# A change to a kernel

A Trainium2 kernel in raw Bass for eight cores. Each change is traced through the code before it is run; then its result is given, and at the end why.

## The inputs

From the reference program:

~~~python
D_MODEL = 1024
BATCH = 1
SEQ = 1024
DEPTH = 1
HEAD_DIM = D_MODEL // 16
ATTN_HEADS = 8
ATTN_KV_HEADS = 2
ATTN_GROUP = ATTN_HEADS // ATTN_KV_HEADS
ATTN_WIDTH = ATTN_HEADS * HEAD_DIM
KV_WIDTH = ATTN_KV_HEADS * HEAD_DIM
WINDOW = 128
BLOCK = 128
ROPE_THETA = 10000.0
POOL_WINDOWS = (2, 4, 8, 16)
POOL_GROUPS = 4
POOL_WIDTH = D_MODEL - ATTN_WIDTH
POOL_CH = POOL_WIDTH // POOL_GROUPS
MIX_WIDTH = ATTN_WIDTH + POOL_WIDTH
IN_WIDTH = ATTN_WIDTH + 2 * KV_WIDTH + POOL_WIDTH
PEER_HEADS = 8
PEER_N_KEYS = 128
PEER_N_EXPERTS = PEER_N_KEYS * PEER_N_KEYS
PEER_TOPK = 16
PEER_QDIM = 256
PEER_HALF = PEER_QDIM // 2
PEER_CHUNK = 128
DEEPNORM_ALPHA = (2.0 * DEPTH) ** 0.25
DEEPNORM_BETA = (8.0 * DEPTH) ** -0.25
LN_EPS = 1e-5
kernel_name = "hybrid_swa_sink_pool_peer_deepnorm_adaln"
_drawn_inputs = setup_inputs
def setup_inputs(seed: int = 0) -> dict:
    key = jax.random.key(seed)
    ks = jax.random.split(key, 20)
    def nrm(k, shape, s):
        return jax.random.normal(k, shape, jnp.float32) * s
    col_scale = jnp.concatenate([
        jnp.ones((ATTN_WIDTH + KV_WIDTH,), jnp.float32),
        jnp.full((KV_WIDTH + POOL_WIDTH,), DEEPNORM_BETA, jnp.float32)])
    return {
        "x": nrm(ks[0], (BATCH, SEQ, D_MODEL), 1.0),
        "c": nrm(ks[1], (BATCH, D_MODEL), 1.0),
        "w_ada": nrm(ks[2], (DEPTH, D_MODEL, 6 * D_MODEL), 0.1 * D_MODEL ** -0.5),
        "b_ada": nrm(ks[3], (DEPTH, 6 * D_MODEL), 0.02),
        "w_in": nrm(ks[4], (DEPTH, D_MODEL, IN_WIDTH), D_MODEL ** -0.5) * col_scale,
        "attn_sinks": nrm(ks[5], (DEPTH, ATTN_HEADS), 1.0),
        "w_pool": nrm(ks[6], (DEPTH, POOL_GROUPS, POOL_CH, POOL_CH), POOL_CH ** -0.5),
        "pool_scale": 1.0 + nrm(ks[7], (DEPTH, POOL_WIDTH), 0.02),
        "w_out": nrm(ks[8], (DEPTH, MIX_WIDTH, D_MODEL), DEEPNORM_BETA * MIX_WIDTH ** -0.5),
        "ln1_g": 1.0 + nrm(ks[9], (DEPTH, D_MODEL), 0.02),
        "ln1_b": nrm(ks[10], (DEPTH, D_MODEL), 0.02),
        "w_pq": nrm(ks[11], (DEPTH, D_MODEL, PEER_HEADS * PEER_QDIM), D_MODEL ** -0.5),
        "peer_k1": nrm(ks[12], (DEPTH, PEER_N_KEYS, PEER_HALF), PEER_HALF ** -0.5),
        "peer_k2": nrm(ks[13], (DEPTH, PEER_N_KEYS, PEER_HALF), PEER_HALF ** -0.5),
        "peer_u": nrm(ks[14], (DEPTH, PEER_N_EXPERTS, D_MODEL), D_MODEL ** -0.5),
        "peer_v": nrm(ks[15], (DEPTH, PEER_N_EXPERTS, D_MODEL), DEEPNORM_BETA),
        "ln2_g": 1.0 + nrm(ks[16], (DEPTH, D_MODEL), 0.02),
        "ln2_b": nrm(ks[17], (DEPTH, D_MODEL), 0.02),
    }
def setup_inputs(seed=0):
    import zlib
    import numpy as np
    out = dict(_drawn_inputs(seed))
    spreads = {}
    factors = {'attn_sinks': 8.0, 'pool_scale': 3.447, 'ln2_g': 2.86, 'ln2_b': 2.874}
    for name, (base, spread) in spreads.items():
        noise = np.random.default_rng([zlib.crc32(name.encode()), seed]).standard_normal(out[name].shape)
        drawn = base * np.exp(spread * noise) if base else spread * noise
        out[name] = __import__('jax').numpy.asarray(drawn.astype(out[name].dtype))
    for name, factor in factors.items():
        out[name] = (out[name] * factor).astype(out[name].dtype)
    return out
~~~

## The kernel

This version passes the check below. Parts that the changes do not touch are left out, as marked.

~~~python
from contextlib import ExitStack
import concourse.bass as bass
from concourse import mybir
ALU = mybir.AluOpType
ACT = mybir.ActivationFunctionType
AX = mybir.AxisListType
F32 = mybir.dt.float32
U32 = mybir.dt.uint32
CORES = 8
P = 128
D = 1024
DC = D // P
NB = 512
HD = 64
HALF = HD // 2
HEADS, KV_HEADS = 8, 2
QW, KVW = HEADS * HD, KV_HEADS * HD
ROTATED = HEADS + KV_HEADS
POOLS = (2, 4, 8, 16)
PG = len(POOLS)
PW = D - QW
QKV_W = QW + 2 * KVW
IN_W = QKV_W + PW
PEER_HEADS, KEYS, TOPK = 8, 128, 16
HALF_Q = 128
STEPS = PEER_HEADS * TOPK
FIRST = 2
ALPHA = 2.0 ** 0.25
EPS = 1e-5
NEG = -1e30
LOWEST = -3.0e38
RECTS = ((0, 2, 16), (2, 5, 5), (5, 8, 2), (8, 16, 1))
CAND = sum((a1 - a0) * w for a0, a1, w in RECTS)
SHIFT1, SCALE1, GATE1, SHIFT2, SCALE2, GATE2 = range(6)
KIND_ORDER = (SCALE1, SHIFT1, GATE1, SCALE2, SHIFT2, GATE2)
PIECE_J = 2
PIECES = DC // PIECE_J
ROWS = ("ln1_g", "ln1_b", "ln2_g", "ln2_b", GATE1, SCALE2, SHIFT2, GATE2)
ROW = {name: n for n, name in enumerate(ROWS)}
C_IDENT = 0
C_COUNT = C_IDENT + P
C_WIDTH = C_COUNT + CAND
M_MASK = 0
M_BAND = M_MASK + 2 * P
M_COS = M_BAND + PG * 2 * P
M_SIN = M_COS + 2 * HALF
M_WIDTH = M_SIN + 2 * HALF
PREV, OWN = 0, 1
OUT_PARTS = (slice(0, 5 * P), slice(5 * P, D))
SLOT = 2 * D
TILE = P // 2
PAIRED = (PEER_HEADS - 1) * TOPK
FOLD_AT = PAIRED + 6
HOT = 16
PER_SLOT = 2
HOT_SLOTS = HOT // PER_SLOT
RING = 14
UP, PICK, DOWN, MOD = "up", "pick", "down", "modulation"
UP_AFTER = (7, 7, 13, 19, 23, 29, 33, 39)
DOWN_AFTER = tuple(k | 1 for k in range(101, 101 + 2 * HOT_SLOTS, 2))
MOD_AFTER = (91, 93, 95, 97)
GATE_AT = MOD_AFTER[-1] + 3
EARLY_ROUTES = 2
ROUTE_AFTER = dict(zip(range(EARLY_ROUTES, PEER_HEADS), (4, 12, 20, 28, 36, 44)))
SHARE_AFTER = {h: k + 4 for h, k in ROUTE_AFTER.items()}
HALVES_AFTER, TURN_AT, SPREAD_FROM = 50, 53, 55
PAIRS_BY_QUERY = {6: 2, 7: 2}
PICKS_BY_QUERY = 2 * sum(PAIRS_BY_QUERY.values())
SOFT_BY_QUERY = {3: 0, 5: 1}
GELU_AT = UP_AFTER[-1] + 3
BATCH, GROUP = 4, 32
BATCHES, GROUPS, PER_GROUP = P // BATCH, P // GROUP, GROUP // BATCH
ROW_BUFS = 6
WEIGHT_LAG = 3
COLD = float(KEYS * KEYS)
def ring_order():
    order = [(UP, n) for n, k in enumerate(UP_AFTER) if k < 0]
    for k in range(STEPS):
        order.append((PICK, k))
        order += [(UP, n) for n, after in enumerate(UP_AFTER) if after == k]
        order += [(DOWN, n) for n, after in enumerate(DOWN_AFTER) if after == k]
        order += [(MOD, n) for n, after in enumerate(MOD_AFTER) if after == k]
    return order
ORDER = ring_order()
TURN = {event: n for n, event in enumerate(ORDER)}
def arrived(turn):
    return 16 * sum({PICK: 1, MOD: 0}.get(ORDER[n][0], PER_SLOT) for n in range(turn % RING, turn + 1, RING))
def on_vector(kind, n):
    return kind in (SCALE1, SHIFT1, GATE1, SCALE2) or (kind == SHIFT2 and n < PIECES - 1)
def pieces_used(kind, n):
    order = [(k, m) for k in KIND_ORDER for m in range(PIECES) if on_vector(k, m) == on_vector(kind, n)]
    return order.index((kind, n)) + 1
class Chain:
    def __init__(self, eng, sem):
        self.eng, self.sem, self.n = eng, sem, 0
    def step(self, ins):
        ins.then_inc(self.sem, 1)
        self.n += 1
    def wait(self):
        self.eng.wait_ge(self.sem, self.n)
    def link(self, ins):
        self.step(ins)
        self.wait()
def build(nc, d):
    with ExitStack() as ctx:
        sb = lambda n, s, t=F32: ctx.enter_context(nc.sbuf_tensor(n, s, t))
        sem = lambda n: ctx.enter_context(nc.semaphore(n))
        early, win = sb("early", [P, 4 * SLOT]), sb("w_in_then_mix_then_wpq", [P, 5 * SLOT])
        wout, wada = sb("w_out_then_wpq", [P, 4 * SLOT]), sb("w_ada_pieces", [P, PIECES, PIECE_J, D])
        hT = early[:, 0:2048].rearrange("p (j t) -> p j t", j=DC)
        acc_a, acc_b, acc_c, acc_d = early[:, 2048:3072], early[:, 3072:4096], early[:, 6144:7168], early[:, 7168:8192]
        ln1 = early[:, 4096:6144].rearrange("p (a n) -> p a n", a=2)
        fold = early[:, 6144:8192].rearrange("p (a n) -> p a n", a=2)
        w_qkv, w_pin = (win[:, a:b].rearrange("p (j n) -> p j n", j=DC) for a, b in ((0, DC * QKV_W), (DC * QKV_W, DC * IN_W)))
        w_out = wout[:, :].rearrange("p (j n) -> p j n", j=DC)
        in_slot = [win[:, n * SLOT:(n + 1) * SLOT] for n in range(5)]
        out_slot = [wout[:, n * SLOT:(n + 1) * SLOT] for n in range(4)]
        ada_slot = [wada[:, n, :, :].rearrange("p j n -> p (j n)") for n in range(PIECES)]
        wpq = [s.rearrange("p (j n) -> p j n", j=DC) for s in (*ada_slot[0:3], *in_slot)]
        slots = [ada_slot[3], early[:, 3 * SLOT:4 * SLOT], *out_slot[0:2], *ada_slot[0:3], in_slot[0], *out_slot[2:4], *in_slot[1:5]]
        hot_w = early[:, 0:HOT * P].rearrange("p (c t) -> p c t", c=HOT)
        uT = early[:, HOT * P:HOT * P + 2 * D].rearrange("p (b j e) -> p b j e", b=2, j=DC)
        one_col = early[:, HOT * P:HOT * P + 2 * GROUP * HOT].rearrange("p (b t c) -> p b t c", b=2, t=GROUP)
        one_row = early[:, HOT * P + D:3 * SLOT].rearrange("p (b t e) -> p b t e", b=ROW_BUFS, t=BATCH)
        at = [0]
        def mix_buffer(width):
            at[0] += width
            return win[:, at[0] - width:at[0]]
        s_all = mix_buffer(HEADS * 2 * P).rearrange("p (h k) -> p h k", h=HEADS)
# ... lines 130 to 134 left out
        pT = mix_buffer(HEADS * 2 * P).rearrange("p (n t) -> p n t", t=P)
        mixT = mix_buffer(D).rearrange("p (j t) -> p j t", j=DC)
        pooledT = mix_buffer(PW)
        v = sb("v", [P, 2, KVW])
        const, mix_const = sb("const", [P, C_WIDTH]), sb("mix_const", [P, M_WIDTH])
        ident, count = const[:, C_IDENT:C_IDENT + P], const[:, C_COUNT:C_COUNT + CAND]
        c_col, c_act, c_rep = sb("c_col", [P, DC]), sb("c_act", [P, DC]), sb("c_rep", [P, DC, P])
        b_col, mod_col = sb("b_col", [P, 2, DC]), sb("mod_col", [P, 2, DC])
        rows, pick_row, ones = sb("rows", [len(ROWS), D]), sb("pick_row", [len(ROWS), len(ROWS), P]), sb("ones", [P, P])
        ln2, gate = sb("ln2", [P, 2, D]), sb("gate", [P, D])
        x, z, h2 = sb("x", [P, D]), sb("z", [P, D]), sb("h2", [P, D])
        h2T, keysT = sb("h2T", [P, DC, P]), sb("keysT", [P, 2, KEYS])
        sink, small, w_pool, pool_col = sb("sink", [P, HEADS]), sb("small", [P, 5, HEADS]), sb("w_pool", [P, PG, P]), sb("pool_col", [P, PG])
        stats, mv, rstd, power = sb("stats", [P, 2, 2, 6]), sb("mean_var", [P, 2, 2]), sb("rstd", [P, 2, 2]), sb("power", [P, 1])
        peer_qT, score = sb("peer_qT", [P, 2, 2, P]), sb("score", [P, PEER_HEADS, 2, KEYS])
        vals, keys_u, keys_f = sb("vals", [P, 2, TOPK]), sb("keys_u", [P, 2, TOPK], U32), sb("keys_f", [P, 2, TOPK])
        rest, cand, cand_rest, cand_e = sb("rest", [P, 2, KEYS]), sb("cand", [P, CAND]), sb("cand_rest", [P, CAND]), sb("cand_e", [P, CAND])
        top, pos_u, pos_f = sb("top", [P, TOPK]), sb("pos_u", [P, TOPK], U32), sb("pos_f", [P, TOPK])
        picked = z[:, 0:TOPK * CAND].rearrange("p (k n) -> p k n", k=TOPK)
        expert_f, expert_u = sb("expert_f", [P, PEER_HEADS, TOPK]), sb("expert_u", [P, STEPS], U32)
        last_u = sb("last_u", [P, 2], U32)
        soft, soft_sum, gates = sb("soft", [P, PEER_HEADS, TOPK]), sb("soft_sum", [P, PEER_HEADS, 2]), sb("gates", [P, STEPS])
        hid, act_u, weight, diag = sb("hid", [P, STEPS]), sb("act_u", [P, STEPS]), sb("weight", [P, STEPS]), sb("diag", [P, 4, P])
        tile_diag = diag[:, :, :].rearrange("p b (c t) -> p (b c) t", c=2)
        iota_row, iota_col = sb("iota_row", [P, P]), sb("iota_col", [P, 1])
# ... lines 160 to 162 left out
        turn_keys, square, key_of_rank, before = (z[:, n * P:(n + 1) * P] for n in range(4))
# ... lines 164 to 169 left out
        ps = ctx.enter_context(nc.psum_tensor("ps", [P, 8 * NB], F32))
        bank = lambda b, n=1: ps[:, b * NB:(b + n) * NB]
# ... lines 172 to 180 left out
        set_up, silu_done, rep_ready = sem("set_up"), sem("silu_done"), sem("rep_ready")
        row_done, row_copied = sem("row_done"), sem("row_copied")
        col_done, x_turned, x_ready, hT_ready = sem("col_done"), sem("x_turned"), sem("x_ready"), sem("hT_ready")
        proj_done, pool_in_done, pin_ready, v_ready = sem("proj_done"), sem("pool_in_done"), sem("pin_ready"), sem("v_ready")
        rope_read, rope_done = sem("rope_read"), sem("rope_done")
        pooled_done, pooledT_ready, qk_turned, qkT_ready = sem("pooled_done"), sem("pooledT_ready"), sem("qk_turned"), sem("qkT_ready")
        scores_done, s_ready, negm_ready, exp_done = sem("scores_done"), sem("s_ready"), sem("negm_ready"), sem("exp_done")
        rden_ready, probs_ready, pT_done, pT_ready = sem("rden_ready"), sem("probs_ready"), sem("pT_done"), sem("pT_ready")
        y_done, mixb_ready, pv_done, mixa_ready = sem("y_done"), sem("mixb_ready"), sem("pv_done"), sem("mixa_ready")
        gate_done, gate_ready, scale2_done, shift2_done = sem("gate_done"), sem("gate_ready"), sem("scale2_done"), sem("shift2_done")
        out_done, var_ready, rstd_ready, h2_ready = sem("out_done"), sem("var_ready"), sem("rstd_ready"), sem("h2_ready")
        h2_turned, h2T_ready, x1_ready = sem("h2_turned"), sem("h2T_ready"), sem("x1_ready")
        q_done, qT_ready, key_scores_done, score_ready = sem("q_done"), sem("qT_ready"), sem("key_scores_done"), sem("score_ready")
        top_ready, soft_done, route_ready, gates_ready = sem("top_ready"), sem("soft_done"), sem("route_ready"), sem("gates_ready")
        hid_ready, gelu_done, weight_ready, diag_ready = sem("hid_ready"), sem("gelu_done"), sem("weight_ready"), sem("diag_ready")
        gate2_in = [sem(f"gate2_in{n}") for n in range(PIECES)]
        slot_free, out_ready = sem("slot_free"), sem("out_ready")
        square_ready, norms_done, rank_ready, hot_keys_done, up_ready = sem("square_ready"), sem("norms_done"), sem("rank_ready"), sem("hot_keys_done"), sem("up_ready")
        u_turned, uT_ready, hot_hid_done, hot_gelu_done = sem("u_turned"), sem("uT_ready"), sem("hot_hid_done"), sem("hot_gelu_done")
        halves_ready, by_pick_turned, row_ones_ready = sem("halves_ready"), sem("by_pick_turned"), sem("row_ones_ready")
        spread_done, hot_w_ready, down_ready = sem("spread_done"), sem("hot_w_ready"), sem("down_ready")
        tile_ready, paired_copied = sem("tile_ready"), sem("paired_copied")
        dve_chain = sem("dve_chain")
        block = ctx.enter_context(nc.Block())
        @block.sync
        def _(sp):
            def load_kind(kind, first=0, end=PIECES):
                for n in range(first, end):
                    if kind != KIND_ORDER[0]:
                        before = KIND_ORDER[KIND_ORDER.index(kind) - 1]
                        sp.wait_ge(ada_by_dve if on_vector(before, n) else ada_by_pe, pieces_used(before, n))
                    sp.dma_start(wada[:, n, :, :], d["w_ada"][kind, n]).then_inc(ada_in[n], 16)
            sp.dma_start(c_col[:, :], d["c"]).then_inc(c_in, 16)
            load_kind(SCALE1)
            sp.dma_start(keysT[:, :, :], d["keysT"]).then_inc(keys_in, 16)
            load_kind(SHIFT1)
            sp.dma_start(b_col[:, :, :], d["b_col"]).then_inc(b_in, 16)
            sp.dma_start(hT[:, :, :], d["xT"]).then_inc(xT_in, 16)
            for n in range(PIECES):
                js = slice(n * PIECE_J, (n + 1) * PIECE_J)
                sp.dma_start(w_qkv[:, js, :], d["w_qkv"][n]).then_inc(w_qkv_in[n], 16)
            sp.dma_start(w_pin[:, :, :], d["w_pin"]).then_inc(w_pin_in, 16)
            for dst, name in ((mix_const[:, :], "mix_const"), (w_pool[:, :, :], "w_pool"), (pool_col[:, :], "pool_scale")):
                sp.dma_start(dst, d[name]).then_inc(mix_in, 16)
            sp.dma_start(sink[:, :], d["attn_sinks"].to_broadcast([P, HEADS])).then_inc(mix_in, 16)
            load_kind(GATE1)
            for n in range(2):
                js = slice(n * DC // 2, (n + 1) * DC // 2)
                sp.dma_start(w_out[:, js, :], d["w_out"][n]).then_inc(w_out_in, 16)
            load_kind(SCALE2)
            load_kind(SHIFT2)
            for h in range(PEER_HEADS):
                if h < 3:
                    sp.wait_ge(ada_by_dve, pieces_used(SHIFT2, h))
                elif h == 3:
                    sp.wait_ge(out_done, 1)
                sp.dma_start(wpq[h], d["w_pq"][h]).then_inc(wpq_in[h], 16)
            for n in range(PIECES):
                turn = TURN[MOD, n]
                sp.wait_ge(slot_free, turn - RING + 1)
                sp.dma_start(slots[turn % RING].rearrange("p (j n) -> p j n", j=PIECE_J), d["w_ada"][GATE2, n]).then_inc(gate2_in[n], 16)
            for n, cols in enumerate(OUT_PARTS):
                sp.wait_ge(out_ready, n + 1)
                sp.dma_start(d["out"][:, cols], z[:, cols]).then_inc(out_stored, 16)
            sp.wait_ge(out_stored, 16 * len(OUT_PARTS))
        @block.gpsimd
        def _(pool):
            nc.gpsimd.memset(ones[:, :], 1.0).then_inc(set_up, 1)
            nc.gpsimd.memset(power[:, :], -0.5).then_inc(set_up, 1)
            for n, (init, kind) in enumerate(((acc_c, GATE1), (acc_d, SCALE2), (h2[:, :], SHIFT2))):
                nc.gpsimd.memset(init, 0.0).then_inc(init_zero, 1)
                pool.wait_ge(init_zero, n + 1)
                pool.dma_start(init[0:1, :], d["rows"][ROW[kind]:ROW[kind] + 1, :]).then_inc(init_in, 16)
            pool.wait_ge(head_in, 32)
            nc.gpsimd.tensor_copy(pick_row[:, :, :], const[0:len(ROWS), 0:len(ROWS)].unsqueeze(2).to_broadcast([len(ROWS), len(ROWS), P])).then_inc(rep_ready, 1)
            pool.wait_ge(silu_done, 1)
            nc.gpsimd.tensor_copy(c_rep[:, :, :], c_act[:, :].unsqueeze(2).to_broadcast([P, DC, P])).then_inc(rep_ready, 1)
            pool.wait_ge(set_up, 2)
            def root(n):
                pool.wait_ge(var_ready, n + 1)
                nc.gpsimd.tensor_tensor(rstd[:, n, 0:1], rstd[:, n, 1:2], power[:, :], ALU.pow).then_inc(rstd_ready, 1)
            by_half = d["uv"].rearrange("e (a n) -> (e a) n", a=2)
            def slot_of(turn):
                if turn == 0:
                    pool.wait_ge(ada_by_pe, pieces_used(SHIFT2, PIECES - 1))
                elif turn == 1:
                    pool.wait_ge(x1_ready, 1)
                elif turn in (2, 3, 8, 9):
                    pool.wait_ge(out_done, 1)
                elif turn < 8:
                    pool.wait_ge(q_done, turn - 3)
                elif turn < RING:
                    pool.wait_ge(q_done, turn - 5)
                else:
                    pool.wait_ge(slot_free, turn - RING + 1)
                return turn % RING
            def gather_hot(turn, n, index):
                slot = slot_of(turn)
                for c in range(PER_SLOT):
                    pool.indirect_dma_start(slots[slot][:, c * D:(c + 1) * D], None, by_half,
                                            bass.IndirectOffsetOnAxis(ap=index[:, n * PER_SLOT + c:n * PER_SLOT + c + 1], axis=0),
                                            bounds_check=2 * KEYS * KEYS - 1, oob_is_err=False).then_inc(uv_in[slot], 16)
            def gather_pick(turn, k):
                if k % TOPK in (0, FIRST):
                    pool.wait_ge(route_ready, 2 * (k // TOPK) + (1 if k % TOPK == 0 else 2))
                slot = slot_of(turn)
                if k == STEPS - 1:
# ... lines 288 to 291 left out
                else:
                    pool.indirect_dma_start(slots[slot], None, d["uv"], bass.IndirectOffsetOnAxis(ap=expert_u[:, k:k + 1], axis=0),
                                            bounds_check=KEYS * KEYS - 1, oob_is_err=False).then_inc(uv_in[slot], 16)
            pool.wait_ge(up_ready, 1)
            gather_hot(TURN[UP, 0], 0, up_u)
            gather_hot(TURN[UP, 1], 1, up_u)
            root(0)
            for turn, (what, n) in enumerate(ORDER):
# ... lines 300 to 305 left out
                elif what == DOWN:
                    if n == 0:
                        pool.wait_ge(down_ready, 1)
                    gather_hot(turn, n, down_u)
            root(1)
        @block.scalar
        def _(act):
            copy = lambda dst, src, scale=1.0: nc.scalar.activation(dst, src, ACT.Copy, scale=scale)
            act.dma_start(const[:, :], d["const"]).then_inc(head_in, 16)
            act.dma_start(rows[:, :], d["rows"]).then_inc(head_in, 16)
            act.wait_ge(c_in, 16)
            nc.scalar.activation(c_act[:, :], c_col[:, :], ACT.Silu).then_inc(silu_done, 1)
            def norm_row(n):
                act.wait_ge(row_done, n + 1)
                copy((ln1, ln2)[n // 2][:, n % 2, :], bank(4 + 2 * (n % 2), 2)).then_inc(row_copied, 1)
            for n in range(4):
                norm_row(n)
            act.wait_ge(x_turned, 1)
            copy(x[:, :], bank(6, 2)).then_inc(x_ready, 1)
            act.wait_ge(rope_read, 1)
            copy(v[:, OWN, :], bank(1)[:, KVW:2 * KVW])
            copy(v[:, PREV, :], bank(3)[:, KVW:2 * KVW]).then_inc(v_ready, 1)
            act.wait_ge(qk_turned, 1)
            copy(qT[:, :, :], bank(5).rearrange("p (j t) -> p j t", t=P))
            copy(kT[:, :, :], bank(3)[:, 0:2 * P].rearrange("p (b t) -> p b t", t=P)).then_inc(qkT_ready, 1)
            act.wait_ge(pool_in_done, 1)
            copy(pin[:, OWN, :], bank(2)).then_inc(pin_ready, 1)
            for r in range(2):
                act.wait_ge(negm_ready, r + 1)
# ... lines 335 to 337 left out
            for r in range(2):
# ... lines 339 to 343 left out
                if r == 0:
                    act.wait_ge(pool_in_done, 2)
                    copy(pin[:, PREV, :], bank(4)).then_inc(pin_ready, 1)
            for n in range(4):
                if n == 2:
                    act.wait_ge(pooled_done, 1)
                    copy(pooledT[:, :], bank(4)).then_inc(pooledT_ready, 1)
                act.wait_ge(pT_done, n + 1)
                copy(pT[:, 4 * n:4 * n + 4, :], bank(2 + n % 2).rearrange("p (j t) -> p j t", t=P)).then_inc(pT_ready, 1)
            act.wait_ge(pv_done, 1)
            copy(mixT[:, 0:4, :], bank(4).rearrange("p (j t) -> p j t", t=P)).then_inc(mixa_ready, 1)
            act.wait_ge(gate_done, 1)
            copy(gate[:, :], bank(6, 2)).then_inc(gate_ready, 1)
            for n in range(2):
                act.wait_ge(h2_turned, n + 1)
                copy(h2T[:, 4 * n:4 * n + 4, :], bank(4 + n).rearrange("p (j t) -> p j t", t=P)).then_inc(h2T_ready, 1)
            def copy_query(h):
                act.wait_ge(q_done, h + 1)
                if h >= 2:
                    act.wait_ge(key_scores_done, h - 1)
                copy(peer_qT[:, h % 2, :, :], bank(2 + h % 2)[:, 0:2 * P].rearrange("p (a t) -> p a t", a=2)).then_inc(qT_ready, 1)
            def copy_score(h):
                act.wait_ge(key_scores_done, h + 1)
                copy(score[:, h, :, :], bank(h % 2)[:, 0:2 * KEYS].rearrange("p (a k) -> p a k", a=2)).then_inc(score_ready, 1)
            def softmax(h):
                act.wait_ge(top_ready, h + 1)
                nc.scalar.activation(soft[:, h, :], soft[:, h, :], ACT.Exp, accum_out=soft_sum[:, h, 0:1]).then_inc(soft_done, 1)
            def weights(k):
                act.wait_ge(hid_ready, k + 1)
                nc.scalar.activation(act_u[:, k:k + 1], hid[:, k:k + 1], ACT.Gelu).then_inc(gelu_done, 1)
                act.wait_ge(gelu_done, k + 1)
                if k % TOPK == 0:
                    act.wait_ge(gates_ready, k // TOPK + 1)
                copy(weight[:, k:k + 1], act_u[:, k:k + 1], gates[:, k:k + 1]).then_inc(weight_ready, 1)
                act.wait_ge(weight_ready, k + 1)
                behind = 8 if k < PAIRED else 4
                if k >= behind:
                    act.wait_ge(slot_free, TURN[PICK, k - behind] + 1)
                if k < PAIRED:
                    copy(tile_diag[:, k % 8, :], ident_tile[:, :], weight[:, k:k + 1]).then_inc(diag_ready, 1)
                else:
                    copy(diag[:, k % 4, :], ident, weight[:, k:k + 1]).then_inc(diag_ready, 1)
            def turned_rows(c):
                act.wait_ge(u_turned, c + 1)
                if c >= 2:
                    act.wait_ge(hot_hid_done, c - 1)
                copy(uT[:, c % 2, :, :], bank(0, 2).rearrange("p (j e) -> p j e", j=DC)).then_inc(uT_ready, 1)
            def hot_gelu(g):
                act.wait_ge(hot_hid_done, 4 * g + 4)
                nc.scalar.activation(hot_w[:, 4 * g:4 * g + 4, :], bank(2 + g % 2).rearrange("p (c t) -> p c t", c=4), ACT.Gelu).then_inc(hot_gelu_done, 1)
            copy_query(0)
            copy_score(0)
            picks = 0
            for h in range(1, PEER_HEADS):
                copy_query(h)
                if h > 1:
                    copy_score(h - 1)
                if h in SOFT_BY_QUERY:
                    softmax(SOFT_BY_QUERY[h])
                for _ in range(2 * PAIRS_BY_QUERY.get(h, 0)):
                    if picks == 0:
                        act.wait_ge(tile_ready, 1)
                    weights(picks)
                    picks += 1
            copy_score(PEER_HEADS - 1)
            for h in range(len(SOFT_BY_QUERY), EARLY_ROUTES):
                softmax(h)
            act.wait_ge(x1_ready, 1)
            for what, n in ORDER:
                if what == UP:
                    for c in range(n * PER_SLOT, (n + 1) * PER_SLOT):
                        turned_rows(c)
                        if c % 4 == 0 and c > 0:
                            hot_gelu(c // 4 - 1)
                elif what == PICK:
                    if n >= PICKS_BY_QUERY:
                        weights(n)
                    if n == GELU_AT:
                        hot_gelu(HOT // 4 - 1)
                    for h, k in ROUTE_AFTER.items():
                        if n == k + 1:
                            softmax(h)
                    if n == GATE_AT:
                        act.wait_ge(gate_done, 2)
                        copy(gate[:, :], bank(0, 2)).then_inc(gate_ready, 1)
                    if n == PAIRED + 1:
                        act.wait_ge(slot_free, TURN[PICK, PAIRED - 1] + 1)
                        for half in range(2):
                            copy(paired[:, half * D:(half + 1) * D], bank(4 + 2 * half, 2)).then_inc(paired_copied, 1)
        @block.tensor
        def _(pe):
            mm = nc.tensor.matmul
            def bias_row(b, half, row, start):
                return mm(bank(b + half), pick_row[:, row, :], rows[:, half * NB:(half + 1) * NB], start=start, stop=True)
# ... lines 438 to 446 left out
                for half in range(2):
                    last = mm(bank(b + half), ones[:, :], acc[:, half * NB:(half + 1) * NB], start=(pieces == PIECES), stop=True)
                return last
            pe.wait_ge(set_up, 2)
            pe.wait_ge(rep_ready, 2)
            def norm_row(n):
                for half in range(2):
                    last = bias_row(4 + 2 * (n % 2), half, n, True)
                last.then_inc(row_done, 1)
            for n in range(4):
                if n >= 2:
                    pe.wait_ge(row_copied, n - 1)
                norm_row(n)
            for n, (kind, acc) in enumerate(((SCALE1, acc_a), (SHIFT1, acc_b))):
                pe.wait_ge(ada_by_dve, pieces_used(kind, PIECES - 1))
                for j in range(DC):
                    last = mm(bank(3 - n)[:, j:j + 1], acc[:, j * P:(j + 1) * P], ones[:, 0:1], start=True, stop=True)
                last.then_inc(col_done, 1)
            pe.wait_ge(row_copied, 4)
            pe.wait_ge(xT_in, 16)
            for j in range(DC):
                last = nc.tensor.transpose(bank(6, 2)[:, j * P:(j + 1) * P], hT[:, j, OWN * P:(OWN + 1) * P], ident)
            last.then_inc(x_turned, 1)
            def project(j0, j1, w, *parts):
                for j in range(j0, j1):
                    for b, block_of, src, width in parts:
                        last = mm(bank(b)[:, 0:width], hT[:, j, block_of * P:(block_of + 1) * P], w[:, j, src:src + width],
                                  start=(j == 0), stop=(j == DC - 1))
                return last
# ... lines 476 to 554 left out
            def queries(h):
# ... lines 556 to 561 left out
                for a in range(2):
                    for j in range(DC):
                        last = mm(bank(2 + e)[:, a * P:(a + 1) * P], wpq[h][:, j, a * HALF_Q:(a + 1) * HALF_Q], h2T[:, j, :],
                                  start=(j == 0), stop=(j == DC - 1))
                last.then_inc(q_done, 1)
            def key_scores(h):
                e = h % 2
# ... lines 569 to 574 left out
            def add_half(k, half):
                slot = slots[TURN[PICK, k] % RING]
                return mm(bank(2 + half), diag[:, k % 4, :], slot[:, D + half * NB:D + (half + 1) * NB], start=False, stop=(k == STEPS - 1))
            def add_expert(k):
                pe.wait_ge(diag_ready, k + 1)
                add_half(k, 0)
                add_half(k, 1).then_inc(slot_free, 1)
# ... lines 582 to 592 left out
            def fold_pairs():
                pe.wait_ge(paired_copied, 2)
                for half in range(2):
                    for r in range(2):
                        mm(bank(2 + half)[r * TILE:(r + 1) * TILE, :], ident_tile[:, :], paired[:, r * D + half * NB:r * D + (half + 1) * NB], start=False, stop=False)
            def turn_rows(c):
                turn = TURN[UP, c // PER_SLOT]
                pe.wait_ge(uv_in[turn % RING], arrived(turn))
                if c == 0:
                    pe.wait_ge(score_ready, PEER_HEADS)
                else:
                    pe.wait_ge(uT_ready, c)
# ... lines 605 to 632 left out
            def add_hot(n):
                turn = TURN[DOWN, n]
                if n == 0:
                    pe.wait_ge(hot_w_ready, GROUPS)
                pe.wait_ge(uv_in[turn % RING], arrived(turn))
                for c in range(n * PER_SLOT, (n + 1) * PER_SLOT):
                    v_rows = slots[turn % RING][:, (c % PER_SLOT) * D:(c % PER_SLOT + 1) * D]
# ... lines 640 to 668 left out
            for what, n in ORDER[:-2]:
# ... lines 670 to 676 left out
                elif what == DOWN:
                    add_hot(n)
                elif what == MOD:
                    add_modulation(n)
                elif PICKS_BY_QUERY <= n < PAIRED and n % 2 == 1:
                    if n == TURN_AT:
                        turn_by_pick()
                    for b in (n - 2 - SPREAD_FROM, n - 1 - SPREAD_FROM):
                        if 0 <= b < BATCHES:
                            spread(b)
                    add_pair(n - 1)
                elif n >= PAIRED:
                    add_expert(n)
                    if n == FOLD_AT:
                        fold_pairs()
            pe.wait_ge(diag_ready, STEPS - 1)
            add_half(STEPS - 2, 0)
            pe.wait_ge(diag_ready, STEPS)
            pe.wait_ge(last_v_in, 16)
            add_half(STEPS - 1, 0).then_inc(slot_free, 1)
            add_half(STEPS - 2, 1)
            add_half(STEPS - 1, 1).then_inc(slot_free, 1)
        @block.vector
        def _(dve):
            V = nc.vector
            chain = Chain(dve, dve_chain)
            dve.wait_ge(head_in, 32)
            V.tensor_tensor(ident_tile[:, :], ident[:, 0:TILE], ident[:, TILE:P], ALU.add).then_inc(tile_ready, 1)
            for lo in range(0, P, CAND):
                chain.step(V.tensor_scalar(iota_row[:, lo:min(lo + CAND, P)], count[:, 0:min(CAND, P - lo)], float(lo), None, ALU.add))
# ... lines 707 to 742 left out
            for j in range(DC):
                V.tensor_scalar(hT[:, j, :], hT[:, j, :], mod_col[:, 0, j:j + 1], mod_col[:, 1, j:j + 1], ALU.mult, ALU.add).then_inc(hT_ready, 1)
            dve.wait_ge(mix_in, 64)
            dve.wait_ge(proj_done, 1)
# ... lines 747 to 761 left out
            def scores_and_max(r):
                hs = slice(4 * r, 4 * r + 4)
                dve.wait_ge(scores_done, r + 1)
                V.scalar_tensor_tensor(s_all[:, hs, :], bank(2 * r, 2).rearrange("p (n k) -> p n k", n=4), HD ** -0.5,
                                       mix_const[:, M_MASK:M_MASK + 2 * P].unsqueeze(1).to_broadcast([P, 4, 2 * P]), ALU.mult, ALU.add).then_inc(s_ready, 1)
                dve.wait_ge(s_ready, r + 1)
                chain.link(V.tensor_reduce(small[:, 0, hs], s_all[:, hs, :], AX.X, ALU.max))
# ... lines 769 to 801 left out
            chain.link(V.tensor_scalar(up_u[:, :], bank(2)[:, KEYS:KEYS + HOT], 2.0, key_rank[:, 3:4], ALU.mult, ALU.add))
            V.tensor_scalar(hot_row[:, :], hot_row[:, :], 1.0, None, ALU.add).then_inc(up_ready, 1)
            def norm_root(n):
                chain.wait()
                chain.link(V.bn_aggr(mv[:, n, :], stats[:, n, :, :]))
                V.tensor_scalar_add(rstd[:, n, 1:2], mv[:, n, 1:2], EPS).then_inc(var_ready, 1)
            def centred(dst, n, gain):
                return V.scalar_tensor_tensor(dst, z[:, :], mv[:, n, 0:1], gain, ALU.subtract, ALU.mult)
            dve.wait_ge(gate_ready, 1)
# ... lines 811 to 816 left out
            norm_root(0)
            dve.wait_ge(row_copied, 2)
            dve.wait_ge(scale2_done, 1)
            for n in range(2):
# ... lines 821 to 825 left out
            dve.wait_ge(rstd_ready, 1)
            V.scalar_tensor_tensor(h2[:, :], h2[:, :], rstd[:, 0, 0:1], fold[:, 1, :], ALU.mult, ALU.add).then_inc(h2_ready, 1)
            chain.link(centred(x[:, :], 0, ln1[:, 0, :]))
            V.scalar_tensor_tensor(x[:, :], x[:, :], rstd[:, 0, 0:1], ln1[:, 1, :], ALU.mult, ALU.add).then_inc(x1_ready, 1)
            def route_keys(h):
                dve.wait_ge(score_ready, h + 1)
                for a in range(2):
                    last = V.max(vals[:, a, 0:8], score[:, h, a, :])
                chain.link(last)
                for a in range(2):
                    V.max_index(keys_u[:, a, 0:8], vals[:, a, 0:8], score[:, h, a, :])
                    last = V.match_replace(rest[:, a, :], vals[:, a, 0:8], score[:, h, a, :], LOWEST)
                chain.link(last)
                for a in range(2):
                    last = V.max(vals[:, a, 8:16], rest[:, a, :])
                chain.link(last)
                for a in range(2):
                    last = V.max_index(keys_u[:, a, 8:16], vals[:, a, 8:16], rest[:, a, :])
                chain.step(last)
                lo = 0
                for a0, a1, w in RECTS:
                    hi, shape = lo + (a1 - a0) * w, [P, a1 - a0, w]
                    last = V.tensor_tensor(cand[:, lo:hi].rearrange("p (a b) -> p a b", b=w), vals[:, 0, a0:a1].unsqueeze(2).to_broadcast(shape),
                                           vals[:, 1, 0:w].unsqueeze(1).to_broadcast(shape), ALU.add)
                    lo = hi
                chain.link(last)
                chain.step(V.tensor_copy(keys_f[:, :, :], keys_u[:, :, :]))
            def route_picks(h):
                chain.wait()
                chain.link(V.max(top[:, 0:8], cand[:, :]))
                V.max_index(pos_u[:, 0:8], top[:, 0:8], cand[:, :])
                chain.link(V.match_replace(cand_rest[:, :], top[:, 0:8], cand[:, :], LOWEST))
                chain.link(V.max(top[:, 8:16], cand_rest[:, :]))
                chain.step(V.max_index(pos_u[:, 8:16], top[:, 8:16], cand_rest[:, :]))
                V.tensor_scalar(soft[:, h, :], top[:, :], top[:, 0:1], None, ALU.subtract).then_inc(top_ready, 1)
                shape = [P, TOPK, HOT]
                chain.link(V.tensor_tensor(is_hot, keys_f[:, 1, :].unsqueeze(2).to_broadcast(shape), hot_key[:, :].unsqueeze(1).to_broadcast(shape), ALU.is_equal))
                chain.link(V.tensor_reduce(hot_flag[:, :], is_hot, AX.X, ALU.max))
                chain.link(V.scalar_tensor_tensor(keys_f[:, 1, :], hot_flag[:, :], COLD, keys_f[:, 1, :], ALU.mult, ALU.add))
                lo = 0
                for a0, a1, w in RECTS:
                    hi, shape = lo + (a1 - a0) * w, [P, a1 - a0, w]
                    V.scalar_tensor_tensor(cand_e[:, lo:hi].rearrange("p (a b) -> p a b", b=w), keys_f[:, 0, a0:a1].unsqueeze(2).to_broadcast(shape),
                                           float(KEYS), keys_f[:, 1, 0:w].unsqueeze(1).to_broadcast(shape), ALU.mult, ALU.add)
                    lo = hi
                chain.wait()
                chain.link(V.tensor_copy(pos_f[:, :], pos_u[:, :]))
                for k in range(TOPK):
                    last = V.scalar_tensor_tensor(picked[:, k, :], count, pos_f[:, k:k + 1], cand_e[:, :], ALU.is_equal, ALU.mult,
                                                  accum_out=expert_f[:, h, k:k + 1])
                    if k == FIRST - 1:
                        chain.link(last)
                        V.tensor_copy(expert_u[:, h * TOPK:h * TOPK + FIRST], expert_f[:, h, 0:FIRST]).then_inc(route_ready, 1)
                chain.link(last)
                if h == PEER_HEADS - 1:
                    for part in range(2):
                        V.tensor_scalar(last_u[:, part:part + 1], expert_f[:, h, TOPK - 1:TOPK], 2.0, float(part), ALU.mult, ALU.add)
                V.tensor_copy(expert_u[:, h * TOPK + FIRST:(h + 1) * TOPK], expert_f[:, h, FIRST:]).then_inc(route_ready, 1)
            def share(h):
                dve.wait_ge(soft_done, h + 1)
                ks = slice(h * TOPK, (h + 1) * TOPK)
                chain.link(V.reciprocal(soft_sum[:, h, 1:2], soft_sum[:, h, 0:1]))
                chain.link(V.tensor_scalar(shares[:, ks], soft[:, h, :], soft_sum[:, h, 1:2], None, ALU.mult))
                V.scalar_tensor_tensor(gates[:, ks], expert_f[:, h, :], COLD, shares[:, ks], ALU.is_lt, ALU.mult).then_inc(gates_ready, 1)
            def hidden(k):
                turn = TURN[PICK, k]
                dve.wait_ge(uv_in[turn % RING], arrived(turn))
                u = slots[turn % RING][:, 0:D]
                V.scalar_tensor_tensor(u, u, 1.0, h2[:, :], ALU.mult, ALU.mult, accum_out=hid[:, k:k + 1]).then_inc(hid_ready, 1)
            def halves():
                V.tensor_scalar(half_u[:, 0, :], expert_u[:, :], 7, KEYS - 1, ALU.logical_shift_right, ALU.bitwise_and)
                chain.link(V.tensor_scalar(half_u[:, 1, :], expert_u[:, :], KEYS - 1, None, ALU.bitwise_and))
                V.tensor_copy(half_f[:, :, :], half_u[:, :, :]).then_inc(halves_ready, 1)
            def take_by_pick():
                dve.wait_ge(by_pick_turned, 1)
                dve.wait_ge(hot_hid_done, HOT)
                chain.link(V.tensor_copy(by_pick[:, :, :], bank(0)[:, 0:3 * P].rearrange("p (a t) -> p a t", a=3)))
# ... lines 903 to 921 left out
            def rows_to_load():
                dve.wait_ge(hot_w_ready, GROUPS)
                chain.link(V.tensor_reduce(hot_used[:, :], hot_w[:, :, :], AX.X, ALU.max, apply_absolute_value=True))
                chain.link(V.tensor_scalar(hot_used[:, :], hot_used[:, :], 0.0, 2 * COLD, ALU.is_equal, ALU.mult))
                V.tensor_tensor(down_u[:, :], hot_used[:, :], hot_row[:, :], ALU.add).then_inc(down_ready, 1)
            def route(h):
                route_keys(h)
                route_picks(h)
            route(0)
            route(1)
            share(0)
            for h in range(2, EARLY_ROUTES):
                route(h)
                share(h - 1)
            dve.wait_ge(h2_ready, 1)
            for k in range(STEPS):
                hidden(k)
                if k == 1:
                    share(EARLY_ROUTES - 1)
                for h in range(EARLY_ROUTES, PEER_HEADS):
                    if k == ROUTE_AFTER[h]:
                        route_keys(h)
                    if k == ROUTE_AFTER[h] + 1:
                        route_picks(h)
                    if k == SHARE_AFTER[h]:
                        share(h)
                if k == HALVES_AFTER:
                    halves()
                b = k - SPREAD_FROM
                if b == 0:
                    take_by_pick()
                if 0 <= b < BATCHES:
                    if b % PER_GROUP == 0:
                        col_ones(b // PER_GROUP)
                    row_ones(b)
                if (b - WEIGHT_LAG) % PER_GROUP == 0 and 0 < (b - WEIGHT_LAG) // PER_GROUP <= GROUPS:
                    hot_weight((b - WEIGHT_LAG) // PER_GROUP - 1)
                if b == BATCHES + WEIGHT_LAG:
                    rows_to_load()
            dve.wait_ge(gate_ready, 2)
            dve.wait_ge(x1_ready, 1)
            dve.wait_ge(row_copied, 4)
            for half in range(2):
                cols = slice(half * NB, (half + 1) * NB)
                dve.wait_ge(slot_free, len(ORDER) - 1 + half)
                chain.link(V.scalar_tensor_tensor(z[:, cols], gate[:, cols], 1.0, bank(2 + half), ALU.add, ALU.mult))
                chain.link(V.scalar_tensor_tensor(z[:, cols], x[:, cols], ALPHA, z[:, cols], ALU.mult, ALU.add))
                chain.step(V.bn_stats(stats[:, 1, half, :], z[:, cols]))
            norm_root(1)
            chain.link(centred(z[:, :], 1, ln2[:, 0, :]))
            dve.wait_ge(rstd_ready, 2)
            for cols in OUT_PARTS:
                V.scalar_tensor_tensor(z[:, cols], z[:, cols], rstd[:, 1, 0:1], ln2[:, 1, cols], ALU.mult, ALU.add).then_inc(out_ready, 1)
def shape_constants(core):
    import numpy as np
    const, mix = np.zeros((P, C_WIDTH), np.float32), np.zeros((P, M_WIDTH), np.float32)
    const[:, C_IDENT:C_IDENT + P] = np.eye(P)
    const[:, C_COUNT:C_COUNT + CAND] = np.arange(CAND)
    q, s = np.arange(P)[:, None], np.arange(2 * P)[None, :]
    rel = q + P - s
    band = (rel >= 0) & (rel < P) & ((s >= P) | (core > 0))
    mix[:, M_MASK:M_MASK + 2 * P] = np.where(band, 0.0, NEG)
    s, t = np.arange(P)[:, None], np.arange(P)[None, :]
    for g, w in enumerate(POOLS):
        tokens = np.minimum(t + 1, w) if core == 0 else w
        own = np.where((s <= t) & (t - s < w), 1.0 / tokens, 0.0) - (s == t)
        prev = np.where((t + P - s < w) & (core > 0), 1.0 / w, 0.0)
        for b, table in ((OWN, own), (PREV, prev)):
            at = M_BAND + (2 * g + b) * P
            mix[:, at:at + P] = table
    freqs = np.float32(10000.0) ** (-np.arange(HALF, dtype=np.float32) / np.float32(HALF))
    for b in (OWN, PREV):
        pos = np.maximum((core - 1 + b) * P + np.arange(P), 0).astype(np.float32)
        ang = pos[:, None] * freqs[None, :]
        mix[:, M_COS + b * HALF:M_COS + (b + 1) * HALF] = np.cos(ang)
        mix[:, M_SIN + b * HALF:M_SIN + (b + 1) * HALF] = np.sin(ang)
    return const, mix
def kernel(x, c, w_ada, b_ada, w_in, attn_sinks, w_pool, pool_scale, w_out, ln1_g, ln1_b,
# ... lines 1000 to 1003 left out
    def by_chunk(w):
        return np.ascontiguousarray(w.reshape(DC, P, -1).transpose(1, 0, 2))
    def by_piece(w, pieces):
        return np.ascontiguousarray(w.reshape(pieces, DC // pieces, P, -1).transpose(0, 2, 1, 3))
# ... lines 1008 to 1026 left out
    for core in range(CORES):
# ... lines 1028 to 1030 left out
    d = {n: nc.dram_tensor(f"in_{n}_dram", a.shape, mybir.dt.from_np(a.dtype), kind="ExternalInput").ap() for n, a in maps[0].items()}
    d["out"] = nc.dram_tensor("out_dram", (P, D), F32, kind="ExternalOutput").ap()
# ... lines 1033 to 1036 left out
~~~

## The check

Each version is built for the chip and then run in the instruction-level simulator with its race detector on. The run must end, and the outputs must be finite and agree with the reference within bounds. A version can fail by a data race, a semaphore race, a deadlock, NaN or inf, wrong values, a read of memory that it has not written, or a refusal by the build. The simulator fills memory that was never written with NaN and refuses most reads of bytes that still belong to an earlier tile.

## Change 1, to the kernel above

~~~diff
--- before.py
+++ after.py
@@ -54,19 +54,20 @@
 HOT = 16
 PER_SLOT = 2
 HOT_SLOTS = HOT // PER_SLOT
-RING = 14
+RING = 15
+NORM_AT = FOLD_AT + 2
 UP, PICK, DOWN, MOD = "up", "pick", "down", "modulation"
 UP_AFTER = (7, 7, 13, 19, 23, 29, 33, 39)
-DOWN_AFTER = tuple(k | 1 for k in range(101, 101 + 2 * HOT_SLOTS, 2))
-MOD_AFTER = (91, 93, 95, 97)
+DOWN_AFTER = tuple(k | 1 for k in range(107, 107 + 2 * HOT_SLOTS, 2))
+MOD_AFTER = (95, 97, 99, 101)
 GATE_AT = MOD_AFTER[-1] + 3
-EARLY_ROUTES = 2
-ROUTE_AFTER = dict(zip(range(EARLY_ROUTES, PEER_HEADS), (4, 12, 20, 28, 36, 44)))
+EARLY_ROUTES, SECOND_ROUTE = 2, 3
+ROUTE_AFTER = dict(zip(range(EARLY_ROUTES, PEER_HEADS), (8, 16, 24, 32, 40, 48)))
 SHARE_AFTER = {h: k + 4 for h, k in ROUTE_AFTER.items()}
-HALVES_AFTER, TURN_AT, SPREAD_FROM = 50, 53, 55
-PAIRS_BY_QUERY = {6: 2, 7: 2}
+HALVES_AFTER, TURN_AT, SPREAD_FROM = 54, 57, 59
+PAIRS_BY_QUERY = {5: 1, 6: 2, 7: 2}
 PICKS_BY_QUERY = 2 * sum(PAIRS_BY_QUERY.values())
-SOFT_BY_QUERY = {3: 0, 5: 1}
+SOFT_BY_QUERY = {3: 0}
 GELU_AT = UP_AFTER[-1] + 3
 BATCH, GROUP = 4, 32
 BATCHES, GROUPS, PER_GROUP = P // BATCH, P // GROUP, GROUP // BATCH
@@ -105,6 +106,7 @@
     with ExitStack() as ctx:
         sb = lambda n, s, t=F32: ctx.enter_context(nc.sbuf_tensor(n, s, t))
         sem = lambda n: ctx.enter_context(nc.semaphore(n))
+        spare = sb("spare", [P, SLOT])
         early, win = sb("early", [P, 4 * SLOT]), sb("w_in_then_mix_then_wpq", [P, 5 * SLOT])
         wout, wada = sb("w_out_then_wpq", [P, 4 * SLOT]), sb("w_ada_pieces", [P, PIECES, PIECE_J, D])
         hT = early[:, 0:2048].rearrange("p (j t) -> p j t", j=DC)
@@ -117,7 +119,7 @@
         out_slot = [wout[:, n * SLOT:(n + 1) * SLOT] for n in range(4)]
         ada_slot = [wada[:, n, :, :].rearrange("p j n -> p (j n)") for n in range(PIECES)]
         wpq = [s.rearrange("p (j n) -> p j n", j=DC) for s in (*ada_slot[0:3], *in_slot)]
-        slots = [ada_slot[3], early[:, 3 * SLOT:4 * SLOT], *out_slot[0:2], *ada_slot[0:3], in_slot[0], *out_slot[2:4], *in_slot[1:5]]
+        slots = [ada_slot[3], early[:, 3 * SLOT:4 * SLOT], *out_slot[0:2], *ada_slot[0:3], in_slot[0], *out_slot[2:4], *in_slot[1:5], spare[:, :]]
         hot_w = early[:, 0:HOT * P].rearrange("p (c t) -> p c t", c=HOT)
         uT = early[:, HOT * P:HOT * P + 2 * D].rearrange("p (b j e) -> p b j e", b=2, j=DC)
         one_col = early[:, HOT * P:HOT * P + 2 * GROUP * HOT].rearrange("p (b t c) -> p b t c", b=2, t=GROUP)
@@ -141,7 +143,7 @@
         c_col, c_act, c_rep = sb("c_col", [P, DC]), sb("c_act", [P, DC]), sb("c_rep", [P, DC, P])
         b_col, mod_col = sb("b_col", [P, 2, DC]), sb("mod_col", [P, 2, DC])
         rows, pick_row, ones = sb("rows", [len(ROWS), D]), sb("pick_row", [len(ROWS), len(ROWS), P]), sb("ones", [P, P])
-        ln2, gate = sb("ln2", [P, 2, D]), sb("gate", [P, D])
+        gate = sb("gate", [P, D])
         x, z, h2 = sb("x", [P, D]), sb("z", [P, D]), sb("h2", [P, D])
         h2T, keysT = sb("h2T", [P, DC, P]), sb("keysT", [P, 2, KEYS])
         sink, small, w_pool, pool_col = sb("sink", [P, HEADS]), sb("small", [P, 5, HEADS]), sb("w_pool", [P, PG, P]), sb("pool_col", [P, PG])
@@ -193,6 +195,7 @@
         q_done, qT_ready, key_scores_done, score_ready = sem("q_done"), sem("qT_ready"), sem("key_scores_done"), sem("score_ready")
         top_ready, soft_done, route_ready, gates_ready = sem("top_ready"), sem("soft_done"), sem("route_ready"), sem("gates_ready")
         hid_ready, gelu_done, weight_ready, diag_ready = sem("hid_ready"), sem("gelu_done"), sem("weight_ready"), sem("diag_ready")
+        spare_clear = sem("spare_clear")
         gate2_in = [sem(f"gate2_in{n}") for n in range(PIECES)]
         slot_free, out_ready = sem("slot_free"), sem("out_ready")
         square_ready, norms_done, rank_ready, hot_keys_done, up_ready = sem("square_ready"), sem("norms_done"), sem("rank_ready"), sem("hot_keys_done"), sem("up_ready")
@@ -247,6 +250,7 @@
         def _(pool):
             nc.gpsimd.memset(ones[:, :], 1.0).then_inc(set_up, 1)
             nc.gpsimd.memset(power[:, :], -0.5).then_inc(set_up, 1)
+            nc.gpsimd.memset(spare[:, :], 0.0).then_inc(spare_clear, 1)
             for n, (init, kind) in enumerate(((acc_c, GATE1), (acc_d, SCALE2), (h2[:, :], SHIFT2))):
                 nc.gpsimd.memset(init, 0.0).then_inc(init_zero, 1)
                 pool.wait_ge(init_zero, n + 1)
@@ -269,8 +273,10 @@
                     pool.wait_ge(out_done, 1)
                 elif turn < 8:
                     pool.wait_ge(q_done, turn - 3)
-                elif turn < RING:
+                elif turn < RING - 1:
                     pool.wait_ge(q_done, turn - 5)
+                elif turn == RING - 1:
+                    pool.wait_ge(spare_clear, 1)
                 else:
                     pool.wait_ge(slot_free, turn - RING + 1)
                 return turn % RING
@@ -317,8 +323,8 @@
             nc.scalar.activation(c_act[:, :], c_col[:, :], ACT.Silu).then_inc(silu_done, 1)
             def norm_row(n):
                 act.wait_ge(row_done, n + 1)
-                copy((ln1, ln2)[n // 2][:, n % 2, :], bank(4 + 2 * (n % 2), 2)).then_inc(row_copied, 1)
-            for n in range(4):
+                copy(ln1[:, n, :], bank(4 + 2 * n, 2)).then_inc(row_copied, 1)
+            for n in range(2):
                 norm_row(n)
             act.wait_ge(x_turned, 1)
             copy(x[:, :], bank(6, 2)).then_inc(x_ready, 1)
@@ -404,10 +410,10 @@
                     if picks == 0:
                         act.wait_ge(tile_ready, 1)
                     weights(picks)
+                    if picks == SECOND_ROUTE:
+                        softmax(1)
                     picks += 1
             copy_score(PEER_HEADS - 1)
-            for h in range(len(SOFT_BY_QUERY), EARLY_ROUTES):
-                softmax(h)
             act.wait_ge(x1_ready, 1)
             for what, n in ORDER:
                 if what == UP:
@@ -453,16 +459,14 @@
                 for half in range(2):
                     last = bias_row(4 + 2 * (n % 2), half, n, True)
                 last.then_inc(row_done, 1)
-            for n in range(4):
-                if n >= 2:
-                    pe.wait_ge(row_copied, n - 1)
+            for n in range(2):
                 norm_row(n)
             for n, (kind, acc) in enumerate(((SCALE1, acc_a), (SHIFT1, acc_b))):
                 pe.wait_ge(ada_by_dve, pieces_used(kind, PIECES - 1))
                 for j in range(DC):
                     last = mm(bank(3 - n)[:, j:j + 1], acc[:, j * P:(j + 1) * P], ones[:, 0:1], start=True, stop=True)
                 last.then_inc(col_done, 1)
-            pe.wait_ge(row_copied, 4)
+            pe.wait_ge(row_copied, 2)
             pe.wait_ge(xT_in, 16)
             for j in range(DC):
                 last = nc.tensor.transpose(bank(6, 2)[:, j * P:(j + 1) * P], hT[:, j, OWN * P:(OWN + 1) * P], ident)
@@ -689,6 +693,9 @@
                     add_expert(n)
                     if n == FOLD_AT:
                         fold_pairs()
+                    if n == NORM_AT:
+                        norm_row(2)
+                        norm_row(3)
             pe.wait_ge(diag_ready, STEPS - 1)
             add_half(STEPS - 2, 0)
             pe.wait_ge(diag_ready, STEPS)
@@ -928,16 +935,15 @@
                 route_keys(h)
                 route_picks(h)
             route(0)
-            route(1)
+            route_keys(1)
             share(0)
-            for h in range(2, EARLY_ROUTES):
-                route(h)
-                share(h - 1)
             dve.wait_ge(h2_ready, 1)
             for k in range(STEPS):
                 hidden(k)
-                if k == 1:
-                    share(EARLY_ROUTES - 1)
+                if k == SECOND_ROUTE:
+                    route_picks(1)
+                if k == SECOND_ROUTE + 2:
+                    share(1)
                 for h in range(EARLY_ROUTES, PEER_HEADS):
                     if k == ROUTE_AFTER[h]:
                         route_keys(h)
@@ -960,7 +966,7 @@
                     rows_to_load()
             dve.wait_ge(gate_ready, 2)
             dve.wait_ge(x1_ready, 1)
-            dve.wait_ge(row_copied, 4)
+            dve.wait_ge(row_done, 4)
             for half in range(2):
                 cols = slice(half * NB, (half + 1) * NB)
                 dve.wait_ge(slot_free, len(ORDER) - 1 + half)
@@ -968,10 +974,10 @@
                 chain.link(V.scalar_tensor_tensor(z[:, cols], x[:, cols], ALPHA, z[:, cols], ALU.mult, ALU.add))
                 chain.step(V.bn_stats(stats[:, 1, half, :], z[:, cols]))
             norm_root(1)
-            chain.link(centred(z[:, :], 1, ln2[:, 0, :]))
+            chain.link(centred(z[:, :], 1, bank(4, 2)))
             dve.wait_ge(rstd_ready, 2)
             for cols in OUT_PARTS:
-                V.scalar_tensor_tensor(z[:, cols], z[:, cols], rstd[:, 1, 0:1], ln2[:, 1, cols], ALU.mult, ALU.add).then_inc(out_ready, 1)
+                V.scalar_tensor_tensor(z[:, cols], z[:, cols], rstd[:, 1, 0:1], bank(6, 2)[:, cols], ALU.mult, ALU.add).then_inc(out_ready, 1)
 def shape_constants(core):
     import numpy as np
     const, mix = np.zeros((P, C_WIDTH), np.float32), np.zeros((P, M_WIDTH), np.float32)
~~~

### Trace

1. The diff, in order.
 - Constants: `RING` 14 to 15; new `NORM_AT` = 118 + 2 = 120; `DOWN_AFTER` 107..121; `MOD_AFTER` 95..101, so `GATE_AT` 104; `ROUTE_AFTER` 8..48; halves/turn/spread at 54/57/59; `PICKS_BY_QUERY` 8 to 10; `SOFT_BY_QUERY` loses query 5. `UP_AFTER` stays (7, 7, 13, ...).
 - Buffers: `spare` [P, 2048] becomes slot 14; `ln2` [P, 2, 1024] goes.
 - Semaphore `spare_clear`, a GpSimd memset of `spare`, a new `slot_of` branch.
 - ScalarE: two norm rows instead of four; `softmax(1)` after pick 3.
 - TensorE: two early norm rows; rows 2 and 3 at n = 120 into banks 4 to 7; `row_copied` wait 4 to 2.
 - VectorE: `route_picks(1)` after hidden(3), `share(1)` after hidden(5); final norm reads banks 4 to 7 behind `row_done` 4.

2. Space: `spare` adds 8192 bytes per partition and `ln2` releases 8192, so the total does not move.

3. Is slot 14 written before it is read? `TURN`: picks 0..7 are turns 0..7, UP 0 and UP 1 are 8 and 9, picks 8..12 are turns 10..14. Pick 12 takes `turn == RING - 1` and waits `spare_clear` 1, after the memset. A gather with a cold index leaves zeros, which are finite. Turns 10 to 13 still wait `q_done` 5 to 8, matching `wpq[4]` to `wpq[7]` in `in_slot[1:5]`. This closes.

4. Do the moved routes deadlock? ScalarE runs picks 0, 1 at query 5, 2..5 at query 6, 6..9 at query 7. `softmax(1)` follows weights(3) and needs `top_ready` 2, set after hidden(3); hidden(3) is what weights(3) needs. `share(1)` after hidden(5) waits `soft_done` 2, and ScalarE reaches that without hidden(6). weights(9) needs hidden(9), behind `route_keys(2)` at k = 8, which needs `score_ready` 3, given at query 3. Pick 9 is turn 11 and waits `q_done` 6. No cycle appears in the printed lines. Routing scratch is also in order: `route_picks(1)` at k = 3 precedes `route_keys(2)` at k = 8.

5. Are banks 4 to 7 free at n = 120? ScalarE copies them to `paired` at n = 113, and `fold_pairs` at 118 has `pe.wait_ge(paired_copied, 2)` ahead of the norm matmuls on TensorE. `add_hot` is partly left out. The four `bias_row` calls use `start=True`, which clears only the bits of their own bank, as the Trainium skill's PSUM page says of `first_mm`. VectorE waits `row_done` 4; rows 0, 1, 2, 3 give four increments, all by TensorE. `centred` has one SBUF and one PSUM tensor input, as does the last operation, so the one-PSUM-input rule holds.

6. Do the shifted late events agree? `take_by_pick` at 59, last spread pair at n = 61 + 30 = 91, last `hot_weight` at k = 94, `rows_to_load` at 94, MOD 0 after 95, DOWN 0 after 107. Each keeps or widens its former distance. All `MOD_AFTER` and `DOWN_AFTER` values are odd, so they fall after whole pairs; the last DOWN follows pick 121, before the two events cut by `ORDER[:-2]`.

7. Does `slot_free` still count turns in order? `slot_of` waits `pool.wait_ge(slot_free, turn - RING + 1)`: value v is read as "turns 0 to v - 1 are consumed". The final waits `len(ORDER) - 1 + half` show one increment per event. So TensorE must consume events in `ORDER`.
 - Before: queries consumed picks 0..7, turns 0..7; then the main loop took UP 0 (turn 8), UP 1 (turn 9), then pick pairs from 8.
 - After: `PICKS_BY_QUERY <= n < PAIRED` starts at 10, so picks 8 and 9 are no longer taken by the main loop. ScalarE makes their diagonals in query 7, ahead of `copy_score(PEER_HEADS - 1)`. The query loop on TensorE is left out, but the printed main loop leaves picks 0..9 to it.
 - `turn_rows(0)` waits `score_ready` 8, hence the whole query phase on ScalarE. UP 0 and UP 1 therefore come after picks 8 and 9 on TensorE, whereas their turns are 8 and 9 against 10 and 11.
 Thus `slot_free` reaches 9 and 10 through picks 8 and 9 while slots 8 and 9 are still unread.

8. Who acts on values 9 and 10? Pick 13 is turn 15, UP 2 turn 16, picks 14 to 19 turns 17 to 22, UP 3 turn 23, pick 20 turn 24. Turn 23 is slot 23 % 15 = 8 and waits `slot_free` 9; turn 24 is slot 9 and waits 10. Slot 8 holds UP 0's rows, which `turn_rows(0)` and `turn_rows(1)` read by TensorE. GpSimd's earlier waits are `slot_free` 1 to 8 and `route_ready` up to 4, the latter from `route_picks(1)` at k = 3. None depends on the UP reads.

9. Could some other wait hold turn 23 back? `gather_hot` has only `slot_of` before its DMAs. `turn_rows(1)` additionally waits `uT_ready` 1, so slot 8 is still live after the first transpose and a ScalarE copy, while GpSimd has only turns 21 to 23 to issue once the value is 10. The DMA write into slot 8 is unordered with TensorE's read, and similarly for slot 9. `turn_rows(0)` waits `uv_in[8]` for UP 0's 32 increments; UP 3's increments go to the same semaphore, and no printed wait keeps them out either.

10. Do ScalarE's waits break too? weights(16) waits `TURN[PICK, 8] + 1` = 11, after picks 0..9 and UP 0; pick 8 has been consumed by then. weights(10) waits 3. Those are safe. The misorder harms only the ring slots of UP 0 and UP 1.

11. Weighing: space, PSUM reuse, spare slot and routing order close. The surviving fault is the count of `slot_free`: picks 8 and 9 freed ahead of UP 0 and UP 1 let turns 23 and 24 overwrite slots 8 and 9 with no ordering against their readers. The order follows from `PICKS_BY_QUERY` = 10 and the unchanged `UP_AFTER`, with the unseen query loop as the remaining uncertainty. The forecast is a data race in SBUF.

Verdict before the run: it fails with a data race (chance of passing: 20 in 100).

### Result

The version failed with a data race.

~~~text
RaceCondition: Single-core race (core 0)
READ(w_out_then_wpq) without proper synchronization with prior op WRITE(w_out_then_wpq) that updates uv_in8 to 48, but this READ only waited on uv_in8 >= 32. The prior op is SDMA packets on SWDGE queue 0 (qPoolDynamic) engines 0,1,2,3,4,5,6,7,8,9,10,11,12,13,14,15 (#29 on engine 0).
Prior Instruction I-258 :  PL DMACopy out=[dt.float32@w_out_then_wpq_set+4096:[[8192, 128], [1, 1024]]] in=[dt.float32@in_uv_dram_set:[[1024, 32768], [1, 1024]], dt.uint32@up_u_set+6:[[16, 128], [1, 1]], R[Pool_val_32767_256]] queue=qPoolDynamic mode=Copy oob_is_err=False cce_op=AluOpType.bypass single_packet=False ant_dge_precooked=False  update:S[uv_in8]+=16
Current Instruction I-2305 :  PE Matmult wait:S[score_ready]>=8 out=[dt.float32@ps_set:[[4096, 128], [1, 128]]] in=[dt.float32@const_set:[[189, 128], [1, 128]], dt.float32@w_out_then_wpq_set+4096:[[8192, 128], [1, 128]]] start_tensor_calc=True stop_tensor_calc=True is_transpose=True tile_size=(128, 128) tile_position=(0, 0) 
~~~

## Trying a fix

Step 7 found it. The write taking uv_in8 to 48 is UP 3's first gather (up_u+6, turn 23, slot 8); the transpose waiting for 32 is turn_rows(0). A repair must give picks 8 and 9 turns 8 and 9, without making UP 0 and UP 1 wait on q_done.

~~~diff
--- before.py
+++ after.py
@@ -58,5 +58,5 @@
 NORM_AT = FOLD_AT + 2
 UP, PICK, DOWN, MOD = "up", "pick", "down", "modulation"
-UP_AFTER = (7, 7, 13, 19, 23, 29, 33, 39)
+UP_AFTER = (9, 9, 13, 19, 23, 29, 33, 39)
 DOWN_AFTER = tuple(k | 1 for k in range(107, 107 + 2 * HOT_SLOTS, 2))
 MOD_AFTER = (95, 97, 99, 101)
@@ -120,5 +120,5 @@
         ada_slot = [wada[:, n, :, :].rearrange("p j n -> p (j n)") for n in range(PIECES)]
         wpq = [s.rearrange("p (j n) -> p j n", j=DC) for s in (*ada_slot[0:3], *in_slot)]
-        slots = [ada_slot[3], early[:, 3 * SLOT:4 * SLOT], *out_slot[0:2], *ada_slot[0:3], in_slot[0], *out_slot[2:4], *in_slot[1:5], spare[:, :]]
+        slots = [ada_slot[3], early[:, 3 * SLOT:4 * SLOT], *out_slot[0:2], *ada_slot[0:3], *in_slot[0:3], *out_slot[2:4], *in_slot[3:5], spare[:, :]]
         hot_w = early[:, 0:HOT * P].rearrange("p (c t) -> p c t", c=HOT)
         uT = early[:, HOT * P:HOT * P + 2 * D].rearrange("p (b j e) -> p b j e", b=2, j=DC)
@@ -270,7 +270,7 @@
                 elif turn == 1:
                     pool.wait_ge(x1_ready, 1)
-                elif turn in (2, 3, 8, 9):
+                elif turn in (2, 3, 10, 11):
                     pool.wait_ge(out_done, 1)
-                elif turn < 8:
+                elif turn < 10:
                     pool.wait_ge(q_done, turn - 3)
                 elif turn < RING - 1:
~~~

ORDER now matches picks 0 to 9, UP 0, UP 1. Turns 25 and 26 reuse the UP slots after slot_free 11 and 12. UP 0 and UP 1 keep out_slot[2:4] behind out_done, so root(0) is not blocked; turns 8 and 9 wait q_done 5 and 6. softmax(2) moves ahead of the UP rows but needs only hidden(9). Left-out aliases or a second fault in the moved routes remain the risk; closure of every printed order outweighs it. Chance of passing: 85 in 100.

The patched version passed the check.

The pass fits the new order: ten early picks, then UP 0 and UP 1; the patched version was not run on a chip. The patch cures the fault and keeps the ten picks. The edits were not tested apart. "must give picks 8 and 9 turns 8 and 9" is false: eight early picks would also restore the order.

## Why change 1 failed

`slot_free` is one count, so by the code's own waits a value v means the first v events of `ORDER` only if TensorE consumes in that order. Before the change `PICKS_BY_QUERY` was 8, exactly the picks ahead of UP 0, which protected slots 8 and 9.

A chip could be harmed: once `slot_free` is 9, no printed wait holds UP 3's gathers until TensorE has read UP 0's rows, so TensorE can transpose UP 3's rows as UP 0's. This was not run on a chip.

The trace in hindsight. Step 7 decided it, and steps 8 and 9 followed it to slot 8. Turns 23 and 24, slots 8 and 9 and waits 9 and 10 hold.

Step 9 is false in "only turns 21 to 23 to issue once the value is 10": turns 21 and 22 wait 7 and 8, and value 10 also admits turn 24.

Step 7 infers the query phase from the main loop's bounds, as the query loop on TensorE is left out; the result settles slot 8. The overwrite of slot 9 by turn 24 is likely but not named. The patched version keeps ten early picks and has neither, since UP 0 and UP 1 now follow pick 9 in `ORDER`.

To carry over. When a change moves ring consumers to an earlier phase under one shared release count, list the consumer's event order against the ring's turn order and check, at each wait, that the events consumed by that count include the last one to use the slot that is refilled.
